# A change to a kernel

A Trainium2 kernel in raw Bass for eight cores. Each change is traced through the code before it is run; then its result is given, and at the end why.

## The inputs

From the reference program:

~~~python
D_MODEL = 2048
BATCH = 4
SEQ = 4096
DEPTH = 1
POOL_WIDTH = D_MODEL // 2
POOL_WINDOWS = (2, 4, 8, 16)
N_POOL_GROUPS = len(POOL_WINDOWS)
POOL_GROUP = POOL_WIDTH // N_POOL_GROUPS
CONV_WIDTH = D_MODEL // 2
CONV_KERNEL = 31
D_FF = ((8 * D_MODEL // 3 + 255) // 256) * 256
N_BRANCHES = 2
IN_WIDTH = POOL_WIDTH + 2 * CONV_WIDTH + N_BRANCHES * D_MODEL
FFN_RESIDUAL_WEIGHT = 0.5
EPS = 1e-6
kernel_name = "gated_pool_conformer_macaron_block"
def setup_inputs(seed: int = 0) -> dict:
    key = jax.random.key(seed)
    ks = jax.random.split(key, 24)
    f32 = jnp.float32
    def nrm(k, shape, fan_in, scale=1.0):
        return (jax.random.normal(k, shape, f32) * (scale * fan_in ** -0.5)).astype(f32)
    def gain(k, shape):
        return (1.0 + 0.02 * jax.random.normal(k, shape, f32)).astype(f32)
    L = DEPTH
    return {
        "x": jax.random.normal(ks[0], (BATCH, SEQ, D_MODEL), f32),
        "ffn1_norm": gain(ks[1], (L, D_MODEL)),
        "ffn1_w_in": nrm(ks[2], (L, D_MODEL, 2 * D_FF), D_MODEL),
        "ffn1_w_out": nrm(ks[3], (L, D_FF, D_MODEL), D_FF),
        "mix_norm": gain(ks[4], (L, D_MODEL)),
        "w_in": nrm(ks[5], (L, D_MODEL, IN_WIDTH), D_MODEL),
        "b_in": (0.02 * jax.random.normal(ks[6], (L, IN_WIDTH), f32)).astype(f32),
        "pool_w_grp": nrm(ks[7], (L, N_POOL_GROUPS, POOL_GROUP, POOL_GROUP), POOL_GROUP),
        "pool_scale": gain(ks[8], (L, POOL_WIDTH)),
        "pool_w_proj": nrm(ks[9], (L, POOL_WIDTH, D_MODEL), POOL_WIDTH),
        "conv_dw": nrm(ks[10], (L, CONV_KERNEL, CONV_WIDTH), CONV_KERNEL),
        "conv_b": (0.02 * jax.random.normal(ks[11], (L, CONV_WIDTH), f32)).astype(f32),
        "conv_ln_g": gain(ks[12], (L, CONV_WIDTH)),
        "conv_ln_b": (0.02 * jax.random.normal(ks[13], (L, CONV_WIDTH), f32)).astype(f32),
        "conv_w_proj": nrm(ks[14], (L, CONV_WIDTH, D_MODEL), CONV_WIDTH),
        "w_out": nrm(ks[15], (L, D_MODEL, D_MODEL), D_MODEL),
        "ffn2_norm": gain(ks[16], (L, D_MODEL)),
        "ffn2_w_in": nrm(ks[17], (L, D_MODEL, 2 * D_FF), D_MODEL),
        "ffn2_w_out": nrm(ks[18], (L, D_FF, D_MODEL), D_FF),
        "final_norm": gain(ks[19], (D_MODEL,)),
    }
~~~

## The kernel

This version passes the check below. Parts that the changes do not touch are left out, as marked.

~~~python
from contextlib import ExitStack
import numpy as np
import concourse.bass as bass
import concourse.mybir as mybir
from concourse.bass_utils import run_bass_kernel_spmd
F32 = mybir.dt.float32
BF16 = mybir.dt.bfloat16
AF = mybir.ActivationFunctionType
ALU = mybir.AluOpType
D = 2048
DFF = 5632
NKD = D // 128
NKF = DFF // 128
# ... lines 14 to 17 left out
HALO = 32
WCOL = T + HALO
NT = TOK_CORE // T
POOLW = 1024
CONVW = 1024
# ... lines 23 to 25 left out
RING = 4
NBANK = 8
C_N1 = 0
C_N2 = C_N1 + NKD
# ... lines 30 to 32 left out
C_PSC = C_BIN + INW // 128
# ... lines 34 to 37 left out
C_MASK = C_CVK + 8 * KCONV
# ... lines 39 to 42 left out
HALVES = [(32, 544), (544, 1056)]
# ... lines 44 to 48 left out
CSLOT = [8, 9, 0, 1, 2, 3, 4, 5]
PLAIN = 2
NB = NKF // 2
NGRP = 2
GB = NB // NGRP
class Sig:
    def __init__(self, name):
        self.name, self.h, self.n, self.turns, self.at = name, None, 0, [], {}
    def put(self, key, by=1, turn=0, first=False):
        self.turns.append((turn, -1 if first else len(self.turns), key, by))
        return self.h, by
    def settle(self):
        n = 0
        for turn, _, key, by in sorted(self.turns, key=lambda x: x[:2]):
# ... lines 63 to 68 left out
class Bank:
    def __init__(self, took):
        self.took, self.held, self.at = took, set(), {}
        self.rewind()
    def rewind(self):
        self.nxt, self.uses = 0, [0] * NBANK
    def give(self, key, d):
        self.at[key] = (d, self.uses[d])
        self.uses[d] += 1
    def before(self, key):
        d, t = self.at[key]
        return self.took[d]["turn", t - 1] if t else None
# ... lines 81 to 84 left out
        self.nxt = (d + 1) % NBANK
        self.at[key] = (d, self.uses[d])
# ... lines 87 to 91 left out
    def put(self, key, part=None, first=False):
        d, t = self.at[key]
        return self.took[d].put((key, part), 1, t, first)
    def read(self, key, part=None):
        return self.took[self.at[key][0]][key, part]
class Counting:
    def matmul(self, *a, **k):
        return self
# ... lines 100 to 103 left out
def emit_program(nc, st, dr):
    def sb(name, shape, dt):
        return st.enter_context(nc.sbuf_tensor(name, shape, dt))
    H = sb("H", [128, NKD, WCOL], BF16)
    BIG = sb("BIG", [128, NPG * PG], F32)
# ... lines 109 to 118 stand in the diff
    banks = [st.enter_context(nc.psum_tensor(f"bank{i}", [128, 512], F32)) for i in range(NBANK)]
    ACTB = BIG[:].bitcast(BF16).rearrange("p (c w) -> p c w", w=WCOL)
    GC = BIG[:, 0:20 * PG].rearrange("p (c w) -> p c w", w=WCOL)
# ... lines 122 to 124 left out
    BIGX = BIG[:].rearrange("p (c w) -> p c w", w=WCOL)
    FLAT = BIG[:].bitcast(BF16)
# ... lines 127 to 132 stand in the diff
    sigs = []
    def sig(name):
        sigs.append(Sig(name))
        return sigs[-1]
# ... lines 137 to 139 left out
    s_prod = sig("products_done")
    s_sum = sig("ones_products_done")
    s_sq, s_h, s_h_even = sig("square_done"), sig("h_written"), sig("h_even_written")
    s_acc, s_acc2 = sig("acc_added"), sig("acc2_added")
    s_root, s_rs = sig("root_done"), sig("inverse_root_done")
# ... lines 145 to 150 stand in the diff
    s_gate, s_merge = sig("gate_sigmoid"), sig("merged")
    s_mean, s_cen, s_lnsq, s_lnr, s_lnn, s_cn = (sig("mean_kept"), sig("centred"), sig("ln_square"),
                                                sig("ln_inverse_root"), sig("ln_scaled"), sig("ln_silu"))
    s_lnroot = sig("ln_root")
    s_ld = {k: sig(f"loaded_{k}") for k in [f"xs{i}" for i in range(4)] + [f"xb{i}" for i in range(22)]
# ... lines 156 to 160 left out
    B = Bank(s_took)
# ... lines 162 to 169 left out
    def uslot(s):
        return BIG[:, (20 + 4 * s) * PG:(24 + 4 * s) * PG].rearrange("p (c w) -> p c w", w=WCOL)
# ... lines 172 to 177 stand in the diff
            full = f == (0, 1)
            self.n, self.nq = (264, 2) if full else (512, 1)
            self.width = self.n * self.nq
            self.base = (0, 528) if full else (32, 544)
        def cols(self, h, q):
            lo = self.base[h] + q * self.n
            return slice(lo, lo + self.n)
        def whole(self, h):
            return slice(self.base[h], self.base[h] + self.width)
        def tmp(self, h, q):
            return slice(h * 528 + q * self.n, h * 528 + q * self.n + self.n)
        def own(self, q):
            return slice(q * self.n, q * self.n + self.n)
# ... lines 191 to 196 stand in the diff
        return pieces[i] if len(pieces) == 3 else (i * 528, i * 528 + 512)
    def home4(j):
        return XS[:, j % 4, :], f"xs{j % 4}"
    def home_hx(j):
# ... lines 201 to 203 left out
    def home_last(j):
# ... lines 205 to 207 left out
    def home_n(j):
# ... lines 209 to 213 left out
    loads, load_no = [], {}
    def w_blocks(wt, nkc, c0, row0=0, key=None):
        load_no[key] = len(loads)
        for kb in range(0, nkc, 16):
            loads.append((wt, row0 + kb, min(16, nkc - kb), c0))
    for tile in range(NT):
        for half in (1, 2):
            for g in range(NGRP):
                for b in range(g * GB, (g + 1) * GB):
# ... lines 223 to 229 stand in the diff
                w_blocks("w_in", NKD, POOLW + b * 256)
                w_blocks("w_in", NKD, POOLW + CONVW + b * 256)
# ... lines 232 to 246 left out
    def tensor(e):
        B.rewind()
        load = {"n": 0}
        def slot():
            n = load["n"]
            load["n"] += 1
            e.wait_ge(*s_ring[n % RING][n])
            return n, ring[n % RING]
# ... lines 255 to 257 left out
        def product(key, nkc, rhs, pieces, ready=None):
            dst = [[B.deal((key, m, i)) for i in range(len(pieces))] for m in range(2)]
            for kb in range(0, nkc, 16):
                nk = min(16, nkc - kb)
                n, w = slot()
                if ready is not None:
                    ready(kb + nk)
                for m in range(2):
                    if kb == 0:
                        for d in dst[m]:
                            free(d)
                    for kc in range(nk):
                        k = kb + kc
                        for (lo, hi), d in zip(pieces, dst[m]):
                            ins = e.matmul(banks[d][:, 0:hi - lo], w[:, kc, m * 128:(m + 1) * 128], rhs(k)[:, lo:hi],
                                           start=(k == 0), stop=(k == nkc - 1))
                    ins.then_inc(*s_prod.put((key, m) if kb + nk == nkc else (key, m, kb)))
                s_prod.put(("slot", n), 0)
        def streamed(key, rhs, pieces, ks, chunk, mid=None):
# ... lines 277 to 309 left out
        def ffn_plain(f, pieces, ready, mid, after0=None):
            for b in range(PLAIN):
                if b == 0:
                    streamed((f, "g", 0), rhs_h, pieces, range(NKD), ready, mid)
                else:
                    product((f, "g", b), NKD, rhs_h, pieces)
# ... lines 316 to 331 stand in the diff
                e.wait_ge(*B.read((key, "X"), "y"))
# ... lines 333 to 341 stand in the diff
            for s, (b, kind, q) in enumerate(hv.steps(g)):
                key = (f, b, kind, q)
                for r, d in roles(key, s % 2, base).items():
                    B.give((key, r), d)
                if q == 0:
                    held[b, kind] = (*slot(), (2 * b + (kind == "u")) % 2)
                n, w, p = held[b, kind]
# ... lines 349 to 383 stand in the diff
                if b == 0:
                    streamed((x, "a", 0), rhs_h, pieces, range(NKD), lambda k: e.wait_ge(*s_h[x, k]), mid)
# ... lines 386 to 393 left out
            def pool_mix(g):
                def ready(k):
# ... lines 396 to 460 left out
        for n, (wt, k0, nk, c0) in enumerate(loads):
# ... lines 462 to 465 left out
    def sync(e):
        xT, outT = dr["xT"], dr["outT"]
        def load_input(t, home, j, key):
            x, h = home(j)
            if t == 0:
                src, dst = rows(xT, j)[:, 0:WCOL], x[:, 0:WCOL]
            else:
                src, dst = rows(xT, j)[:, HALO + t * T:HALO + (t + 1) * T], x[:, HALO:WCOL]
            e.dma_start(out=dst, in_=src).then_inc(*s_ld[h].put((key, j), 16))
        def load(name, home, j, key, lo=HALO):
            x, h = home(j)
            e.dma_start(out=x[:, lo:WCOL], in_=rows(dr[name], j)[:, lo:WCOL]).then_inc(*s_ld[h].put((key, j), 16))
        def store(name, home, j, key, lo=HALO):
# ... lines 479 to 484 left out
        def out_stage(key, name, home, pieces, again, lo=HALO, ahead=4, side=None, read=None):
            for cb in range(8):
                for j in (2 * cb, 2 * cb + 1):
                    e.wait_ge(*added(key, j, len(pieces) - 1))
                    store(name, home, j, key, lo)
                for j in (2 * cb, 2 * cb + 1):
                    if j + ahead < NKD:
                        if read is not None:
                            e.wait_ge(*read(j))
                        e.wait_ge(*s_st[home(j)[1]][key, j])
                        again(j + ahead)
                if side is not None:
                    side(cb)
        def ffn(t, half, source, name, pieces, lo, first):
# ... lines 499 to 511 left out
        for t in range(NT):
            pieces = pieces_of(t)
            lo = pieces[0][0]
            f = (t, 1)
            if t:
                e.wait_ge(*s_prod[(((0, 2), "y", 1), 7), 1])
                load_input(t, home_n, 0, (f, "n"))
                e.wait_ge(*s_sq[(0, 2), 15])
                for j in (12, 13):
                    e.wait_ge(*s_st[home_hx(j + 2)[1]][((0, 2), "y", 1), j + 2])
                    load_input(t, home_n, j, (f, "n"))
                for j in range(4):
                    e.wait_ge(*s_xn[f, 12 + j])
                    load("x4", home4, j, "fin")
                for j in range(NKD):
                    e.wait_ge(*s_fin[0, j])
                    out(home4, j, 0, home4(j)[1])
                    if j + 4 < NKD:
                        e.wait_ge(*s_so[home4(j)[1]][0, j])
# ... lines 531 to 548 left out
            e.wait_ge(*s_prod[((x, "y"), 7), 1])
            for j in range(12):
                e.wait_ge(*s_st[home4(j)[1]][(x, "y"), j])
# ... lines 552 to 554 left out
            if t < NT - 1:
                for j in range(2):
                    e.wait_ge(*last_stored(y0, j))
                    load("x4", home_hx, j, y1)
                for j in range(2):
                    e.wait_ge(*last_stored(y0, 2 + j))
                    load_input(t + 1, home_hn, j, (f, "next"))
                e.wait_ge(*s_act[f, NB - 1])
                for j in range(1, 12):
                    load_input(t + 1, home_n, j, ((t + 1, 1), "n"))
                def side(cb):
                    for j in (2 * cb, 2 * cb + 1):
                        if j + 2 < NKD:
                            e.wait_ge(*s_h[(t + 1, 1), j])
                            load_input(t + 1, home_hn, j + 2, (f, "next"))
                out_stage(y1, "x4", home_hx, HALVES, lambda j: load("x4", home_hx, j, y1), ahead=2, side=side,
                          read=lambda j: s_sq[f, j])
            else:
# ... lines 573 to 575 left out
                e.wait_ge(*s_act[f, NB - 1])
# ... lines 577 to 595 left out
    def scalar(e):
        def feed(key, j, x, n, prev, gain=None, hkey=None):
            t = n % 4
            if prev is not None:
                e.wait_ge(*prev)
            lo = WCOL - x.shape[1]
            e.activation(out=TMP[t][:, 0:x.shape[1]], in_=x, func=AF.Square).then_inc(*s_sq.put((key, j)))
            if gain is not None:
                e.activation(out=H[:, j, lo:WCOL], in_=x, func=AF.Copy, scale=cst(gain + j)).then_inc(
                    *s_h.put((hkey, j)))
        def roots(key, n, lo0, dst, at=None):
            cuts = [(1024, 1056), (0, 352), (352, 512), (512, 704), (704, 1024)] if lo0 == 0 else [
                (32, 288), (288, 544), (544, 800), (800, 1056)]
            for lo, hi in cuts:
# ... lines 610 to 619 left out
                e.activation(out=dst[:, lo:hi], in_=banks[d][:, off:off + hi - lo], func=AF.Sqrt, bias=cst(C_EPS),
                             scale=1.0 / n).then_inc(*B.put(bkey, ("root", lo)))
        def ffn_in(f, pieces, hook=None):
            hv = Halves(f)
            roots(f, D, pieces[0][0], RS)
            for b in range(PLAIN):
                for m in range(2):
                    for i in range(len(pieces)):
                        a, z = tl(pieces, i)
                        tt = TMP[(2 * b + m) % 4]
                        e.wait_ge(*B.read(((f, "g", b), m, i)))
# ... lines 631 to 633 left out
                    hook()
            e.wait_ge(*s_xn[f, "all"])
# ... lines 636 to 647 stand in the diff
                if r is None:
                    e.wait_ge(*B.read((key, "XY"[m]), "c"))
                    e.activation(out=tt, in_=tt, func=AF.Silu).then_inc(*s_silu.put((f, b, m, h, q)))
                else:
                    d, _ = B.at[key, r]
                    e.activation(out=tt, in_=banks[d][:, 0:hv.n], func=AF.Silu).then_inc(*B.put((key, r), "silu"))
            prev = None
# ... lines 655 to 695 stand in the diff
            roots(x, D, lo0, RS)
            def sigmoid(out, key, m, i, n, col):
                d, _ = B.at[key, m, i]
                e.activation(out=out, in_=banks[d][:, 0:n], func=AF.Sigmoid, bias=cst(col)).then_inc(
                    *B.put((key, m, i)))
            for b in range(4):
                if b >= 2:
                    for m in range(2):
                        j = 2 * b + m
                        e.wait_ge(*s_prod[(x, "a", b), m])
                        for i, (lo, hi) in enumerate(pieces):
                            d, _ = B.at[(x, "a", b), m, i]
# ... lines 708 to 811 left out
        for j in range(NKD):
            x, h = home_n(j)
            e.wait_ge(*s_ld[h][((0, 1), "n"), j])
# ... lines 815 to 817 left out
        for t in range(NT):
# ... lines 819 to 821 left out
            if t:
                def fin():
                    roots(("fin", 0), D, HALO, ACC)
# ... lines 825 to 839 stand in the diff
                        x, h = home_hn(j)
# ... lines 841 to 849 stand in the diff
            def __init__(self, acc, s, key, sqkey, lo, done, tmps):
                self.acc, self.s, self.key, self.sqkey, self.lo, self.done = acc, s, key, sqkey, lo, done
                self.tmps, self.k, self.fed = tmps, 0, 0
            def flush(self):
                lo, n = self.lo, WCOL - self.lo
                while self.k < self.fed:
                    j = self.k
                    if j:
                        in0 = TMP[self.tmps(0)][:, 0:n] if j == 1 else self.acc[:, lo:WCOL]
                        e.wait_ge(*s_sq[self.sqkey, j])
                        if j > 1:
                            e.wait_ge(*self.s[self.key, j - 1])
                        e.tensor_tensor(out=self.acc[:, lo:WCOL], in0=in0, in1=TMP[self.tmps(j)][:, 0:n],
                                        op=ALU.add).then_inc(*self.s.put((self.key, j)))
                        if j == 1:
                            self.s.put((self.key, 0), 0)
                    else:
                        e.wait_ge(*s_sq[self.sqkey, 0])
                    self.k += 1
                    if self.k == NKD:
                        self.s.put(self.done, 0)
# ... lines 871 to 913 left out
        def ffn_operands(f, pieces, gain):
# ... lines 915 to 927 left out
            def order(b, kind):
                for _ in range(share.get((b, kind), 0)):
                    scaled(left.pop(0))
                if (b, kind) == (PLAIN - 1, "u"):
                    e.wait_ge(*s_xn[f, "all"])
                    for name, out, in0, in1, op in (
# ... lines 934 to 936 left out
                        e.tensor_tensor(out=out[:, :, 0:hv.width], in0=in0, in1=in1, op=op).then_inc(
                            *s_op.put((f, name)))
                    weight_sums((f, PLAIN, "g"), "cbaed")
            def rest():
                e.wait_ge(*s_prod[(f, "u", PLAIN - 1), 1])
                for name, k, c in (("S6", 0, R), ("S7", 8, L)):
# ... lines 943 to 962 stand in the diff
            parts = ["cbaed"] if hv.nq == 1 else ["cba", "ed"]
            def difference(key, m):
                _, b, kind, q = key
                r = "XY"[m]
                d, _ = B.at[key, r]
                sn = SN[1 + m][:, hv.own(q)]
                e.wait_ge(*s_prod[key, 7 - m])
                if kind == "g":
                    out = TMP[(2 * b + m) % 4][:, hv.tmp(m, q)]
                    if q == 0 and m == 0:
                        e.wait_ge(*s_act[f, b - 2])
# ... lines 974 to 978 left out
            def product(key, m, h):
                _, b, kind, q = key
                e.tensor_tensor(out=ACTB[:, (2 * b + m) % (2 * GB), hv.cols(h, q)], in0=SN[1 + m][:, hv.own(q)],
                                in1=TMP[(2 * b + m) % 4][:, hv.tmp(h, q)], op=ALU.mult).then_inc(
                                    *s_act.put((f, b, m, h, q)))
            def finish(key):
                _, b, kind, q = key
                for m in range(2):
                    difference(key, m)
                    if kind == "u":
                        e.wait_ge(*B.read((key, "XY"[m]), "c"))
                        e.wait_ge(*s_silu[f, b, m, m, q])
                        product(key, m, m)
                if kind == "u" and q == hv.nq - 1:
                    s_act.put((f, b), 0)
                    hook(b)
# ... lines 995 to 1006 stand in the diff
                    nb, nkind, _ = steps[s + hv.nq - q]
                    weight_sums((f, nb, nkind), parts[q])
                if kind == "u":
                    for m in range(2):
                        e.wait_ge(*B.read((key, "BD"[m]), ("c12", "c21")[m]))
                        e.wait_ge(*B.read(((f, b, "g", q), "BD"[m]), "silu"))
                        product(key, m, 1 - m)
                prev = key
            finish(prev)
        def out_stage(key, home, pieces, scale, acc, loaded, side=None):
            for cb in range(8):
                if acc is not None:
                    acc.flush()
                for m in range(2):
                    j = 2 * cb + m
                    x, h = home(j)
                    e.wait_ge(*s_prod[(key, cb), m])
                    e.wait_ge(*s_ld[h][loaded, j])
                    for i, (a, z) in enumerate(pieces):
                        d, _ = B.at[(key, cb), m, i]
                        e.scalar_tensor_tensor(out=x[:, a:z], in0=banks[d][:, 0:z - a], scalar=scale, in1=x[:, a:z],
                                               op0=ALU.mult, op1=ALU.add).then_inc(*B.put(((key, cb), m, i)))
                    if acc is not None:
# ... lines 1030 to 1035 stand in the diff
            x = ("x", t)
            lo0 = pieces[0][0]
            cv = {"n": 0, "ready": 0, "t": 0.0}
            pe = {"t": 0.0}
            steps = {k: sum(max(hi - lo, 60) / 2400.0 + 0.0022 for lo, hi in p)
# ... lines 1041 to 1232 left out
        for j in range(NKD):
            x, h = home_n(j)
            if j % 2 == 0:
                e.wait_ge(*s_ld[h][((0, 1), "n"), j])
                e.tensor_scalar(out=H[:, j, :], in0=x[:, 0:WCOL], scalar1=cst(C_N1 + j), scalar2=None,
                                op0=ALU.mult).then_inc(*s_h_even.put(((0, 1), j)))
# ... lines 1239 to 1241 left out
        def ffn(f, pieces, gain, home, acc, side, hook):
            order, rest = ffn_operands(f, pieces, gain)
            ffn_plain(f, pieces, order)
# ... lines 1245 to 1260 stand in the diff
            f = (t, 1)
            def hook(b):
# ... lines 1263 to 1266 left out
                elif b <= PLAIN + 8:
                    if b == PLAIN + 1:
                        e.wait_ge(*s_rs[("fin", 0), 800])
                    for j in (2 * (b - PLAIN) - 2, 2 * (b - PLAIN) - 1):
                        x, h = home4(j)
                        e.wait_ge(*s_ld[h]["fin", j])
# ... lines 1273 to 1276 left out
            out_stage((x, "y"), home4, HALVES, 1.0, Acc(ACC, s_acc, x, x, HALO, (t, 2), lambda j: j % 4), x)
            f = (t, 2)
            if t < NT - 1:
                sn = Acc(ACC2, s_acc2, "side", (f, "next"), HALO, (t + 1, 1), lambda j: 2 + j % 2)
                def side(cb):
                    sn.flush()
                    sn.fed = 2 * cb + 2
                    if cb == 7:
                        sn.flush()
                ffn(f, HALVES, C_N3, home_hx, Acc(ACC, s_acc, f, f, HALO, ("fin", t), lambda j: j % 2), side,
                    lambda b: None)
            else:
                ffn(f, HALVES, C_N3, home_last, Acc(ACC, s_acc, f, f, HALO, ("fin", t), lambda j: j % 4), None,
                    lambda b: None)
        inverse(("fin", NT - 1), HALO, ACC)
        e.wait_ge(*s_rs[("fin", NT - 1), 800])
        for j in list(range(4, NKD)) + list(range(4)):
            if j < 4:
                e.wait_ge(*s_ld[f"xb{j}"]["last", j])
# ... lines 1296 to 1332 left out
    def put(col, vec):
        n = vec.shape[0] // 128
        c[:, col:col + n] = vec.reshape(n, 128).T
# ... lines 1336 to 1396 left out
~~~

## The check

Each version is built for the chip and then run in the instruction-level simulator with its race detector on. The run must end, and the outputs must be finite and agree with the reference within bounds. A version can fail by a data race, a semaphore race, a deadlock, NaN or inf, wrong values, a read of memory that it has not written, or a refusal by the build. The simulator fills memory that was never written with NaN and refuses most reads of bytes that still belong to an earlier tile. The race detector takes semaphore waits and drains, with what follows from them, as order. Queue order serves between TensorE's matmuls and transposes, except in the row-tile case below; on another engine it does not order a compute instruction's write after an earlier compute instruction's read, whatever the distance. It also counts as data races, when nothing orders them, two engines on one PSUM bank and 32-partition quadrant, reads included; two matmuls from different row tiles of one tiling mode into one bank and quadrant; and two Pool instructions in which different Q7 cores both read or both write the same 16 partitions, the cores being counted from each operand's start partition. A wait on an engine's compute instruction covers its earlier compute instructions. Most reads of SBUF or PSUM bytes last written under another tensor's name are refused, padding included.

## Change 1, to the kernel above

~~~diff
--- before.py
+++ after.py
@@ -109,10 +109,11 @@
     SG = sb("SG", [128, 8 * PG], F32)
     CST = sb("CST", [128, NCST], F32)
     ONES = sb("ONES", [128, 128], F32)
-    TMP = [sb(f"TMP{i}", [128, WCOL], F32) for i in range(4)]
-    RS = sb("RS", [128, WCOL], F32)
+    TMPS = sb("TMP", [128, 4, WCOL], F32)
+    TMP = [TMPS[:, i, :] for i in range(4)]
+    RSA = sb("RS", [128, 2, WCOL], F32)
+    RS, ACC2 = RSA[:, 0, :], RSA[:, 1, :]
     ACC = sb("ACC", [128, WCOL], F32)
-    ACC2 = sb("ACC2", [128, WCOL], F32)
     GH = sb("GH", [128, 8, HALO], F32)
     UH = sb("UH", [128, 8, 16], F32)
     ring = [sb(f"ring{i}", [128, 16, 256], BF16) for i in range(RING)]
@@ -127,6 +128,9 @@
     XN = ACTB[:, 6:22, :]
     E1, E2, E3 = [FLAT[:, (22 + 4 * i) * WCOL:(26 + 4 * i) * WCOL].rearrange("p (k w) -> p k w", w=528)
                   for i in range(3)]
+    TMPB = TMPS[:].rearrange("p c w -> p (c w)").bitcast(BF16).rearrange("p (k w) -> p k w", w=528)
+    RSB = RSA[:].rearrange("p c w -> p (c w)").bitcast(BF16).rearrange("p (k w) -> p k w", w=528)
+    OE = [(TMPB[:, 0:8, :], TMPB[:, 8:16, :], RSB), (E1, E2, E3)]
     WS = [[FLAT[:, 34 * WCOL + (3 * p + i) * 1024:34 * WCOL + (3 * p + i + 1) * 1024].rearrange(
         "p (k c) -> p k c", c=128) for i in range(3)] for p in range(2)]
     SN = [BIG[:, (40 + i) * PG:(41 + i) * PG] for i in range(3)]
@@ -145,6 +149,7 @@
     s_silu, s_act = sig("silu_done"), sig("act_written")
     s_xn, s_op, s_copied, s_ws = (sig("ffn_input_normalised"), sig("operand_summed"), sig("operand_copied"),
                                   sig("weights_summed"))
+    s_less = sig("snapshot_subtracted")
     s_fin = sig("final_norm_done")
     s_norm, s_gsig, s_glu, s_gh = sig("input_normalised"), sig("glu_sigmoid"), sig("glu_done"), sig("glu_halo_kept")
     s_conv, s_pw, s_u, s_uh = sig("conv_done"), sig("pool_window"), sig("pool_input"), sig("pool_halo_kept")
@@ -172,6 +177,8 @@
     def ptile(s):
         return BIG[:, (28 + 4 * s) * PG:(32 + 4 * s) * PG].rearrange("p (c w) -> p c w", w=WCOL)
     def added(key, j, i):
+        if len(key) == 3 and j >= 2:
+            return B.read(((key, j // 2, Halves(key[0]).nq - 1), "XY"[j % 2]), "c")
         return B.read(((key, j // 2), j % 2, i))
     class Halves:
         def __init__(self, f):
@@ -191,6 +198,8 @@
         def steps(self, g):
             return [(b, kind, q) for b in range(max(PLAIN, g * GB), (g + 1) * GB) for kind in "gu"
                     for q in range(self.nq)]
+        def out_steps(self):
+            return [(cb, q) for cb in range(1, 8) for q in range(self.nq)]
     def roles(key, p, base):
         return {r: (base + 4 * p + i) % NBANK for i, r in enumerate("BDXY")}
     def tl(pieces, i):
@@ -223,7 +232,7 @@
                     w_blocks(f"ffn{half}_w_in", NKD, b * 256, 0, ((tile, half), b, "g"))
                     w_blocks(f"ffn{half}_w_in", NKD, DFF + b * 256, 0, ((tile, half), b, "u"))
                 for cb in range(8):
-                    w_blocks(f"ffn{half}_w_out", 2 * GB, cb * 256, 2 * GB * g)
+                    w_blocks(f"ffn{half}_w_out", 2 * GB, cb * 256, 2 * GB * g, (((tile, half), "y", g), cb))
             if half == 2:
                 continue
             for b in range(4):
@@ -316,16 +325,20 @@
                 product((f, "u", b), NKD, rhs_h, pieces)
                 if b == 0 and after0 is not None:
                     after0()
+        def terms(key, r, wt, rhs, n, start, stop, name):
+            d, _ = B.at[key, r]
+            nk = wt.shape[1]
+            for k in range(nk):
+                ins = e.matmul(banks[d][:, 0:n], wt[:, k, :], rhs(k), start=(start and k == 0),
+                               stop=(stop and k == nk - 1), skip_group_check=True)
+            ins.then_inc(*s_prod.put((key, name)))
+        def free_role(key, r):
+            if B.before((key, r)) is not None:
+                e.wait_ge(*B.before((key, r)))
         def ffn_seven(f, g):
             hv = Halves(f)
             base = B.nxt
             held = {}
-            def seven(key, r, wt, rhs, start, stop, name):
-                d, _ = B.at[key, r]
-                for k in range(8):
-                    ins = e.matmul(banks[d][:, 0:hv.n], wt[:, k, :], rhs(k), start=(start and k == 0),
-                                   stop=(stop and k == 7), skip_group_check=True)
-                ins.then_inc(*s_prod.put((key, name)))
             def tail(key):
                 b, kind, q = key[1:]
                 n, w, p = held[b, kind]
@@ -333,9 +346,9 @@
                 e.wait_ge(*s_ws[f, b, kind, "e"])
                 if (b, kind, g) == (PLAIN, "g", 0):
                     e.wait_ge(*s_op[f, "S7"])
-                seven(key, "X", w[:, 8:16, 0:128], lambda k: H[:, 8 + k, hv.cols(0, q)], False, True, 7)
+                terms(key, "X", w[:, 8:16, 0:128], lambda k: H[:, 8 + k, hv.cols(0, q)], hv.n, False, True, 7)
                 e.wait_ge(*s_ws[f, b, kind, "d"])
-                seven(key, "Y", w[:, 0:8, 128:256], lambda k: H[:, k, hv.cols(1, q)], False, True, 6)
+                terms(key, "Y", w[:, 0:8, 128:256], lambda k: H[:, k, hv.cols(1, q)], hv.n, False, True, 6)
                 if q == hv.nq - 1:
                     s_prod.put(("slot", n), 0)
             prev = None
@@ -349,35 +362,98 @@
                 first = s < hv.nq and g == 0
                 if first:
                     e.wait_ge(*s_op[f, "S4"])
-                if B.before((key, "D")) is not None:
-                    e.wait_ge(*B.before((key, "D")))
-                seven(key, "D", w[:, 8:16, 128:256], lambda k: E3[:, k, hv.own(q)], True, False, 4)
+                free_role(key, "D")
+                terms(key, "D", w[:, 8:16, 128:256], lambda k: E3[:, k, hv.own(q)], hv.n, True, False, 4)
                 if first:
                     e.wait_ge(*s_op[f, "S3"])
-                if B.before((key, "B")) is not None:
-                    e.wait_ge(*B.before((key, "B")))
-                seven(key, "B", w[:, 0:8, 0:128], lambda k: E2[:, k, hv.own(q)], True, False, 3)
+                free_role(key, "B")
+                terms(key, "B", w[:, 0:8, 0:128], lambda k: E2[:, k, hv.own(q)], hv.n, True, False, 3)
                 if prev is not None:
                     tail(prev)
                 e.wait_ge(*B.read((key, "B"), "m3"))
                 e.wait_ge(*s_ws[f, b, kind, "c"])
                 if first:
                     e.wait_ge(*s_copied[f, "B22"])
-                seven(key, "B", WS[p][0], lambda k: H[:, 8 + k, hv.cols(1, q)], False, True, 5)
+                terms(key, "B", WS[p][0], lambda k: H[:, 8 + k, hv.cols(1, q)], hv.n, False, True, 5)
                 e.wait_ge(*B.read((key, "D"), "x"))
                 e.wait_ge(*s_ws[f, b, kind, "b"])
                 if first:
                     e.wait_ge(*s_copied[f, "B11"])
-                seven(key, "D", WS[p][1], lambda k: H[:, k, hv.cols(0, q)], False, True, 2)
+                terms(key, "D", WS[p][1], lambda k: H[:, k, hv.cols(0, q)], hv.n, False, True, 2)
                 e.wait_ge(*s_ws[f, b, kind, "a"])
-                seven(key, "X", WS[p][2], lambda k: E1[:, k, hv.own(q)], False, False, 1)
+                terms(key, "X", WS[p][2], lambda k: E1[:, k, hv.own(q)], hv.n, False, False, 1)
                 prev = key
             tail(prev)
+            B.nxt = (base + 4 * (len(hv.steps(g)) % 2)) % NBANK
         def ffn_out(f, g, pieces):
+            y = (f, "y", g)
+            hv = Halves(f)
+            S1, S3, S4 = OE[g]
             def ready(k):
                 e.wait_ge(*s_act[f, g * GB + k // 2 - 1])
-            for cb in range(8):
-                product(((f, "y", g), cb), 2 * GB, lambda k: ACTB[:, k, :], pieces, ready if cb == 0 else None)
+            product((y, 0), 2 * GB, lambda k: ACTB[:, k, :], pieces, ready)
+            base = B.nxt
+            held = {}
+            def more(key, r, m, h, name):
+                cb, q = key[1:]
+                terms(key, r, held[cb, 6][1][:, 0:2 * GB - 16, m * 128:(m + 1) * 128],
+                      lambda k: ACTB[:, 16 + k, hv.cols(h, q)], hv.n, False, True, name)
+            def tail(key):
+                cb, q = key[1:]
+                more(key, "X", 0, 0, "11")
+                more(key, "Y", 1, 1, "22")
+                if q == hv.nq - 1:
+                    s_prod.put(("slot", held[cb, 6][0]), 0)
+            prev = None
+            for s, (cb, q) in enumerate(hv.out_steps()):
+                key = (y, cb, q)
+                p = cb % 2
+                for r, d in roles(key, s % 2, base).items():
+                    B.give((key, r), d)
+                if q == 0:
+                    held[cb, 16] = slot()
+                n, w = held[cb, 16]
+                if s == 0:
+                    e.wait_ge(*s_op[y, "S4"])
+                free_role(key, "D")
+                terms(key, "D", w[:, 8:16, 128:256], lambda k: S4[:, k, hv.own(q)], hv.n, True, False, 4)
+                if s == 0:
+                    e.wait_ge(*s_op[y, "S3"])
+                free_role(key, "B")
+                terms(key, "B", w[:, 0:8, 0:128], lambda k: S3[:, k, hv.own(q)], hv.n, True, False, 3)
+                if prev is not None:
+                    tail(prev)
+                e.wait_ge(*B.read((key, "B"), "m3"))
+                e.wait_ge(*s_ws[y, cb, "c"])
+                terms(key, "B", WS[p][0], lambda k: ACTB[:, 8 + k, hv.cols(1, q)], hv.n, False, False, 5)
+                e.wait_ge(*B.read((key, "D"), "x"))
+                e.wait_ge(*s_ws[y, cb, "b"])
+                terms(key, "D", WS[p][1], lambda k: ACTB[:, k, hv.cols(0, q)], hv.n, False, False, 2)
+                e.wait_ge(*s_ws[y, cb, "a"])
+                if s == 0:
+                    e.wait_ge(*s_op[y, "S1"])
+                terms(key, "X", WS[p][2], lambda k: S1[:, k, hv.own(q)], hv.n, False, False, 1)
+                if q == 0:
+                    held[cb, 6] = slot()
+                e.wait_ge(*B.read((key, "B"), "c12"))
+                more(key, "B", 0, 1, "12")
+                e.wait_ge(*B.read((key, "D"), "c21"))
+                more(key, "D", 1, 0, "21")
+                e.wait_ge(*B.read((key, "X"), "y"))
+                e.wait_ge(*s_ws[y, cb, "e"])
+                if s == 0:
+                    e.wait_ge(*s_op[y, "S7"])
+                terms(key, "X", w[:, 8:16, 0:128], lambda k: ACTB[:, 8 + k, hv.cols(0, q)], hv.n, False, False, 7)
+                e.wait_ge(*s_ws[y, cb, "d"])
+                if s == 0:
+                    e.wait_ge(*s_op[y, "S6"])
+                terms(key, "Y", w[:, 0:8, 128:256], lambda k: ACTB[:, k, hv.cols(1, q)], hv.n, False, False, 6)
+                if q == hv.nq - 1:
+                    s_prod.put(("slot", n), 0)
+                prev = key
+            tail(prev)
+            s_prod.put(((y, 7), 1), 0)
+            B.nxt = (base + 4 * (len(hv.out_steps()) % 2)) % NBANK
         def mixer(t, pieces, mid):
             x = ("x", t)
             for b in range(4):
@@ -636,12 +712,18 @@
             e.wait_ge(*s_prod[(f, "u", PLAIN - 1), 1])
             e.copy(out=H[:, 8:16, hv.whole(1)], in_=XN[:, 8:16, hv.whole(1)]).then_inc(*s_copied.put((f, "B22")))
             e.copy(out=H[:, 0:8, hv.whole(0)], in_=XN[:, 0:8, hv.whole(0)]).then_inc(*s_copied.put((f, "B11")))
+        def snap(hv, key, r, part, sn, scale=1.0):
+            d, _ = B.at[key, r]
+            e.activation(out=SN[sn][:, hv.own(key[-1])], in_=banks[d][:, 0:hv.n], func=AF.Copy,
+                         scale=scale).then_inc(*B.put((key, r), part))
+        def x_to_y(hv, key):
+            if B.before((key, "Y")) is not None:
+                e.wait_ge(*B.before((key, "Y")))
+            dx, dy = B.at[key, "X"][0], B.at[key, "Y"][0]
+            e.activation(out=banks[dy][:, 0:hv.n], in_=banks[dx][:, 0:hv.n], func=AF.Copy).then_inc(
+                *B.put((key, "X"), "y"))
         def ffn_seven(f, g):
             hv = Halves(f)
-            def snap(key, r, part, sn):
-                d, _ = B.at[key, r]
-                e.activation(out=SN[sn][:, hv.own(key[3])], in_=banks[d][:, 0:hv.n], func=AF.Copy).then_inc(
-                    *B.put((key, r), part))
             def gate(key, m, h, r=None):
                 b, q = key[1], key[3]
                 tt = TMP[(2 * b + m) % 4][:, hv.tmp(h, q)]
@@ -655,41 +737,60 @@
             for b, kind, q in hv.steps(g):
                 key = (f, b, kind, q)
                 e.wait_ge(*s_prod[key, 3])
-                snap(key, "B", "m3", 0)
+                snap(hv, key, "B", "m3", 0)
                 if prev is not None and prev[2] == "g":
                     gate(prev, 0, 0)
                     gate(prev, 1, 1)
                 e.wait_ge(*s_prod[key, 5])
                 if prev is not None:
                     e.wait_ge(*(B.read((prev, "Y"), "c") if prev[2] == "g" else s_act[f, prev[1], 1, 1, prev[3]]))
-                snap(key, "B", "c12", 1)
+                snap(hv, key, "B", "c12", 1)
                 if kind == "g":
                     if q == 0:
                         e.wait_ge(*s_act[f, b - 2])
                     gate(key, 0, 1, "B")
                 e.wait_ge(*s_prod[key, 2])
-                snap(key, "D", "c21", 2)
+                snap(hv, key, "D", "c21", 2)
                 if kind == "g":
                     gate(key, 1, 0, "D")
                 e.wait_ge(*s_prod[key, 1])
-                if B.before((key, "Y")) is not None:
-                    e.wait_ge(*B.before((key, "Y")))
-                dx, dy = B.at[key, "X"][0], B.at[key, "Y"][0]
-                e.activation(out=banks[dy][:, 0:hv.n], in_=banks[dx][:, 0:hv.n], func=AF.Copy).then_inc(
-                    *B.put((key, "X"), "y"))
+                x_to_y(hv, key)
                 prev = key
         def y_of(key):
             return (key, "y") if key[0] == "x" else (key, "y", 1)
-        def out_stage(key, home, pieces, gain, hkey, lo=HALO, side=None):
+        def finished(key, cb, home, pieces, gain, hkey, lo, side):
+            for j in (2 * cb, 2 * cb + 1):
+                x, _ = home(j)
+                e.wait_ge(*added(y_of(key), j, len(pieces) - 1))
+                n = j if side is None else 4 * cb + j % 2
+                back = 4 if side is None else 2
+                feed(key, j, x[:, lo:WCOL], n, s_acc[key, j - back] if j >= back else None, gain, hkey)
+            if side is not None:
+                side(cb)
+        def out_stage(key, home, pieces, gain, hkey, lo=HALO):
             for cb in range(8):
-                for j in (2 * cb, 2 * cb + 1):
-                    x, _ = home(j)
-                    e.wait_ge(*added(y_of(key), j, len(pieces) - 1))
-                    n = j if side is None else 4 * cb + j % 2
-                    back = 4 if side is None else 2
-                    feed(key, j, x[:, lo:WCOL], n, s_acc[key, j - back] if j >= back else None, gain, hkey)
-                if side is not None:
-                    side(cb)
+                finished(key, cb, home, pieces, gain, hkey, lo, None)
+        def ffn_out(f, g, home=None, pieces=None, gain=None, hkey=None, lo=HALO, side=None):
+            y = (f, "y", g)
+            hv = Halves(f)
+            prev = None
+            for cb, q in hv.out_steps():
+                key = (y, cb, q)
+                e.wait_ge(*s_prod[key, 3])
+                snap(hv, key, "B", "m3", 0)
+                e.wait_ge(*s_prod[key, 5])
+                if prev is not None:
+                    e.wait_ge(*s_less[prev, 1])
+                snap(hv, key, "B", "c12", 1, -0.5)
+                e.wait_ge(*s_prod[key, 2])
+                snap(hv, key, "D", "c21", 2, -0.5)
+                e.wait_ge(*s_prod[key, 1])
+                x_to_y(hv, key)
+                if g == NGRP - 1 and q == 0:
+                    finished(f, cb - 1, home, pieces, gain, hkey, lo, side)
+                prev = key
+            if g == NGRP - 1:
+                finished(f, 7, home, pieces, gain, hkey, lo, side)
         def mixer(t, pieces):
             x = ("x", t)
             lo0 = pieces[0][0]
@@ -825,15 +926,17 @@
                 ffn_in(f, pieces, fin)
             else:
                 ffn_in(f, pieces)
-            for g in range(NGRP):
-                ffn_seven(f, g)
-            out_stage(f, home4, pieces, C_N2, ("x", t), lo)
+            ffn_seven(f, 0)
+            ffn_out(f, 0)
+            ffn_seven(f, 1)
+            ffn_out(f, 1, home4, pieces, C_N2, ("x", t), lo)
             mixer(t, pieces)
             out_stage(("x", t), home4, HALVES, C_N3, (t, 2))
             f = (t, 2)
             ffn_in(f, HALVES)
-            for g in range(NGRP):
-                ffn_seven(f, g)
+            ffn_seven(f, 0)
+            ffn_out(f, 0)
+            ffn_seven(f, 1)
             if t < NT - 1:
                 def side(cb):
                     for j in (2 * cb, 2 * cb + 1):
@@ -841,9 +944,9 @@
                         e.wait_ge(*s_ld[h][(f, "next"), j])
                         feed((f, "next"), j, x[:, HALO:WCOL], 2 + j % 2,
                              s_acc2["side", j - 2] if j >= 2 else None, C_N1, (t + 1, 1))
-                out_stage(f, home_hx, HALVES, None, None, side=side)
+                ffn_out(f, 1, home_hx, HALVES, side=side)
             else:
-                out_stage(f, home_last, HALVES, None, None)
+                ffn_out(f, 1, home_last, HALVES)
         roots(("fin", NT - 1), D, HALO, ACC)
     def vector(e):
         class Acc:
@@ -943,20 +1046,37 @@
                     e.tensor_tensor(out=H[:, k:k + 8, c], in0=XN[:, k:k + 8, L], in1=XN[:, k:k + 8, R],
                                     op=ALU.add).then_inc(*s_op.put((f, name)))
             return order, rest
-        def weight_sums(pair, which):
-            f, n = pair[0], load_no[pair]
-            w, p = ring[n % RING], (2 * pair[1] + (pair[2] == "u")) % 2
+        def weight_sums(key, which):
+            n = load_no[key]
+            if len(key) == 3:
+                f, b, kind = key
+                w, p, last = ring[n % RING], (2 * b + (kind == "u")) % 2, Halves(f).nq - 1
+                if b == GB:
+                    free = ((f, "y", 0), 6 + (kind == "u"), last)
+                else:
+                    free = (f, b - 1, kind, last) if b > PLAIN else None
+            else:
+                (f, _, g), cb = key
+                w, p, last = ring[n % RING], cb % 2, Halves(f).nq - 1
+                free = (key[0], cb - 2, last) if cb > 2 else (f, (g + 1) * GB - 1, "gu"[p], last)
             a11, a12, a21, a22 = w[:, 0:8, 0:128], w[:, 8:16, 0:128], w[:, 0:8, 128:256], w[:, 8:16, 128:256]
             e.wait_ge(*s_ring[n % RING][n])
             for c in which:
                 out, in0, in1, op = {"c": (WS[p][0], a11, a12, ALU.add), "b": (WS[p][1], a21, a22, ALU.add),
                                      "a": (WS[p][2], a11, a22, ALU.add), "e": (a12, a12, a22, ALU.subtract),
                                      "d": (a21, a21, a11, ALU.subtract)}[c]
-                if c == "c" and pair[1] > PLAIN:
-                    e.wait_ge(*s_prod[(f, pair[1] - 1, pair[2], Halves(f).nq - 1), 1])
+                if c == "c" and free is not None:
+                    e.wait_ge(*s_prod[free, 1])
                 if c == "e":
-                    e.wait_ge(*s_ws[(*pair, "a")])
-                e.tensor_tensor(out=out, in0=in0, in1=in1, op=op).then_inc(*s_ws.put((*pair, c)))
+                    e.wait_ge(*s_ws[(*key, "a")])
+                e.tensor_tensor(out=out, in0=in0, in1=in1, op=op).then_inc(*s_ws.put((*key, c)))
+        def share(key, hv):
+            e.wait_ge(*B.read((key, "B"), "m3"))
+            if B.before((key, "X")) is not None:
+                e.wait_ge(*B.before((key, "X")))
+            dx, dd = B.at[key, "X"][0], B.at[key, "D"][0]
+            e.tensor_tensor(out=banks[dx][:, 0:hv.n], in0=banks[dd][:, 0:hv.n], in1=SN[0][:, hv.own(key[-1])],
+                            op=ALU.add).then_inc(*B.put((key, "D"), "x", True))
         def ffn_seven(f, g, hook):
             hv = Halves(f)
             steps = hv.steps(g)
@@ -995,12 +1115,7 @@
             prev = None
             for s, (b, kind, q) in enumerate(steps):
                 key = (f, b, kind, q)
-                e.wait_ge(*B.read((key, "B"), "m3"))
-                if B.before((key, "X")) is not None:
-                    e.wait_ge(*B.before((key, "X")))
-                dx, dd = B.at[key, "X"][0], B.at[key, "D"][0]
-                e.tensor_tensor(out=banks[dx][:, 0:hv.n], in0=banks[dd][:, 0:hv.n], in1=SN[0][:, hv.own(q)],
-                                op=ALU.add).then_inc(*B.put((key, "D"), "x", True))
+                share(key, hv)
                 if prev is not None:
                     finish(prev)
                 if s + hv.nq - q < len(steps):
@@ -1030,6 +1145,81 @@
                         acc.fed = j + 1
                 if side is not None:
                     side(cb)
+            if acc is not None:
+                acc.flush()
+        def ffn_out(f, g, home, pieces, acc, side):
+            y = (f, "y", g)
+            hv = Halves(f)
+            steps = hv.out_steps()
+            S1, S3, S4 = OE[g]
+            L, R = hv.whole(0), hv.whole(1)
+            a, z = ACTB[:, 0:8, :], ACTB[:, 8:16, :]
+            def quarter(key, r, m, h, name):
+                cb, q = key[1:]
+                d, _ = B.at[key, r]
+                x, _ = home(2 * cb + m)
+                c = hv.cols(h, q)
+                e.wait_ge(*s_prod[key, name])
+                if h == m:
+                    e.wait_ge(*s_less[key, m])
+                e.scalar_tensor_tensor(out=x[:, c], in0=banks[d][:, 0:hv.n], scalar=0.5, in1=x[:, c],
+                                       op0=ALU.mult, op1=ALU.add).then_inc(*B.put((key, r), "c"))
+            def finish(key):
+                quarter(key, "X", 0, 0, "11")
+                quarter(key, "Y", 1, 1, "22")
+                if acc is not None and key[2] == hv.nq - 1:
+                    acc.fed = 2 * key[1] + 2
+            e.wait_ge(*s_act[f, (g + 1) * GB - 1])
+            for name, out, in0, in1, op in (("S4", S4, z[:, :, L], a[:, :, L], ALU.subtract),
+                                            ("S3", S3, a[:, :, R], z[:, :, R], ALU.subtract),
+                                            ("S1", S1, a[:, :, L], z[:, :, R], ALU.add)):
+                e.tensor_tensor(out=out[:, :, 0:hv.width], in0=in0, in1=in1, op=op).then_inc(*s_op.put((y, name)))
+            weight_sums((y, 1), "cba")
+            for m in range(2):
+                x, h = home(m)
+                e.wait_ge(*s_prod[(y, 0), m])
+                e.wait_ge(*s_ld[h][y, m])
+                for i, (lo, hi) in enumerate(pieces):
+                    d, _ = B.at[(y, 0), m, i]
+                    e.scalar_tensor_tensor(out=x[:, lo:hi], in0=banks[d][:, 0:hi - lo], scalar=0.5, in1=x[:, lo:hi],
+                                           op0=ALU.mult, op1=ALU.add).then_inc(*B.put(((y, 0), m, i)))
+            if acc is not None:
+                acc.fed = 2
+            weight_sums((y, 1), "ed")
+            prev = None
+            for s, (cb, q) in enumerate(steps):
+                key = (y, cb, q)
+                share(key, hv)
+                if prev is not None:
+                    finish(prev)
+                if s == 0:
+                    for name, out, in0, in1 in (("S7", z[:, :, L], z[:, :, L], z[:, :, R]),
+                                                ("S6", a[:, :, R], a[:, :, L], a[:, :, R])):
+                        e.tensor_tensor(out=out, in0=in0, in1=in1, op=ALU.add).then_inc(*s_op.put((y, name)))
+                if cb < 7:
+                    weight_sums((y, cb + 1), "cbaed" if hv.nq == 1 else ("cba", "ed")[q])
+                if acc is not None and q == 0:
+                    acc.flush()
+                    if cb > 1 and side is not None:
+                        side(cb - 2)
+                for m in range(2):
+                    x, h = home(2 * cb + m)
+                    c = hv.cols(m, q)
+                    e.wait_ge(*s_ld[h][y, 2 * cb + m])
+                    e.wait_ge(*B.read((key, "BD"[m]), ("c12", "c21")[m]))
+                    e.tensor_tensor(out=x[:, c], in0=SN[1 + m][:, hv.own(q)], in1=x[:, c], op=ALU.add).then_inc(
+                        *s_less.put((key, m)))
+                quarter(key, "B", 0, 1, "12")
+                quarter(key, "D", 1, 0, "21")
+                prev = key
+            if g == 0:
+                weight_sums((f, GB, "g"), "cba")
+            finish(prev)
+            if g == 0:
+                weight_sums((f, GB, "g"), "ed")
+            if side is not None:
+                side(6)
+                side(7)
             if acc is not None:
                 acc.flush()
         def mixer(t, pieces):
@@ -1245,16 +1435,10 @@
             rest()
             for g in range(NGRP):
                 ffn_seven(f, g, hook)
-                def between(cb):
-                    if cb == 6:
-                        weight_sums((f, GB, "g"), "cba")
-                    elif cb == 7:
-                        weight_sums((f, GB, "g"), "ed")
-                y = (f, "y", g)
                 if g == 0:
-                    out_stage(y, home4, pieces, 0.5, None, y, between)
+                    ffn_out(f, g, home4, pieces, None, None)
                 else:
-                    out_stage(y, home, pieces, 0.5, acc, y, side)
+                    ffn_out(f, g, home, pieces, acc, side)
         for t in range(NT):
             pieces = pieces_of(t)
             lo = pieces[0][0]
~~~

### Trace

1. The hunks in order:
 - Buffers: TMP0–3 become views of `TMPS`; RS and ACC2 become views of `RSA`.
 - `TMPB`, `RSB` and `OE` give operand homes for the second product: TMP/RS/ACC2 for g=0, `(E1, E2, E3)` for g=1.
 - `s_less` is new. `added` gets a branch for three-part keys, and `out_steps` is new.
 - `w_blocks` for w_out gets keys.
 - TensorE: `seven` becomes `terms`; `ffn_out` now runs a seven-product scheme over cb 1–7.
 - ScalarE: `snap` and `x_to_y` are lifted out; a new `ffn_out` writes SN[0..2].
 - VectorE: `weight_sums` takes a second key form and writes WS in the out stage; `share` is lifted out; a new `ffn_out` writes OE, sums in place in ACTB, and adds quarters into x.
 - The drivers call the new functions and `between` is removed. No hunk lies inside `sync`.

2. Shapes. TMPS holds 4*1056 = 4224 fp32, or 8448 bf16 = 16*528, so `TMPB` has 16 rows. RSA holds 2112 fp32 = 4224 bf16 = 8*528, so `RSB` has 8 rows. S1, S3 and S4 need eight rows each, which matches. The total space does not change.

3. Does g=0 overwrite TMP, RS or ACC2 while they are in use? VectorE first runs `e.wait_ge(*s_act[f, (g + 1) * GB - 1])`, with GB = 11. This is its own last product, and a wait covers the engine's earlier instructions: the TMP readers and the RS readers in the normalisation. ScalarE's silu writes to TMP precede those products through `s_silu` and "silu". In g=1, ScalarE's gate first writes TMP after `s_prod[key, 5]`, a matmul issued after the last S1 and S3 reads. Closed.

4. Weight slots. w_out takes 22 rows, so two blocks per cb: 16 and 6. `load_no` names the first. At step cb VectorE sums cb+1's block; its ring slot is the one of cb-1's first block (n-4), which term 6 of that column (for cb 0, `product`) releases with `s_prod.put(("slot", n), 0)`. WS parity is cb%2, and "c" waits for `s_prod[free, 1]`, with free = cb-2, or the last "g"/"u" step for cb 1 and 2. Term 1 is the last WS reader of a step. "e" rewrites a12 and "d" a21 in place: "e" waits for "a", terms 4 and 3 read a22 and a11, and the raw a12 and a21 go only to VectorE's own sums. For (f, 11, "g") the parity is 22%2 = 0 and free is cb 6. Closed.

5. Can the three engines block each other? First step, cb=1: TensorE's term 4 needs S4 and term 3 needs S3, both issued by VectorE before anything that waits on this step. ScalarE copies "m3", VectorE runs `share`, TensorE does 5 after "c" and "m3", then 2 after "x", then 1. Terms 12 and 21 wait for the column's second weight block and for ScalarE's snapshots. Terms 7 and 6 wait for "e" and "d", issued after cb 0's additions, and for S7 and S6, issued after `share`.
 A middle step, cb=4: VectorE's `finish` waits for names "11" and "22" of cb=3, issued in `tail(prev)` after terms 4 and 3 of cb=4. ScalarE feeds cb=3 after `x_to_y`, whose term 1 needs sums made in step 3. VectorE's `acc.flush` then needs those squares (j up to 7). Feeding j=6 needs `s_acc` 2, flushed in step 3. With two q steps, "cba" and "ed" for the next column are split over q=0 and q=1, before their uses.
 Last step: TensorE issues the final `tail`, then VectorE finishes, and ScalarE runs `finished(f, 7, ...)`. No cycle in the printed lines.

6. Snapshots. ScalarE writes SN[0] at "m3" of the next step after `share` read it: TensorE's term 2 waited for "x", and ScalarE waited for `s_prod[key, 2]`. SN[1] and SN[2] wait for `s_less[prev, 1]`. The factor -0.5 makes x lose half of the snapshot, of which X still holds term 3 and Y term 4, added later with 0.5. PSUM reads and writes here go from ScalarE and VectorE only, one PSUM input each, except `share`, which takes one PSUM input and one SBUF input. Legal.

7. In-place ACTB sums. S7 needs z[L] free of readers. Term 5 reads z[R] and term 2 reads a[L], both left unchanged. The raw z[L] and a[R] are read by `product((y, 0))` on TensorE, and `share` at s=0 waits for "m3", hence for term 3, issued after that product. Closed.

8. Does anything else use E1–E3, WS or SN in the g=1 out stage? Before the change `ffn_seven` was the only printed user, and it ended at `s_act[f, NB - 1]`. SYNC still has, for f = (t, 2) with t < NT - 1:
 `e.wait_ge(*s_act[f, NB - 1])`
 `for j in range(1, 12): load_input(t + 1, home_n, j, ((t + 1, 1), "n"))`.
 These 11 DMAs start once activation block 21 is written, which is when the new g=1 `ffn_out` begins. T = 1056-32 = 1024 and a core has 4*4096/8 = 2048 tokens, so NT = 2 and t=0 takes this branch.

9. Where do these 11 loads land? The body of `home_n` is left out, so the place is derived from capacity. The slots of `s_ld` include xs0–3 and xb0–21. GC is 20*PG wide and CSLOT reaches 9, so ten rows of WCOL and PG = 528; SN at pages 40–42 then lies in BIGX rows 20 and 21. ACTB's 22 bf16 rows fill BIGX rows 0–10, which TensorE reads to the end of the out stage. E1–E3 start at bf16 row 22 and end at 34: BIGX rows 11–16. WS runs from bf16 row 34 over 6144 elements: rows 17–19. XS is in use by `home_hx` and `home_hn`. That leaves exactly rows 11–21, eleven rows, for eleven loads. Even the four rows of XS would not hold eleven.

10. Follow it. VectorE passes its `s_act[f, 21]` wait and writes S4 into E3, S3 into E2 and S1 into E1; it then writes WS, and ScalarE writes SN. SYNC, past the same semaphore value, writes x rows of the next tile into the same bytes. No printed wait in `sync` names `s_op`, `s_ws`, `s_less` or a late `s_prod` before the eleven loads. Nothing orders the DMA writes against the VectorE writes or TensorE's reads of S1, S3, S4. The old out stage did not touch those rows, so the old wait sufficed. The unchanged wait is now too early.

11. The last tile also keeps `e.wait_ge(*s_act[f, NB - 1])` before left-out loads to `home_last`; the lines do not show where, so nothing rests on it.

12. Weighing. Shapes, rings, banks and progress close. The eleven early loads meet the new g=1 operands on every schedule, in tile 0's second feed-forward, and no ordering exists. Corrupted sums would follow from the same cause, but the race detector should report the unordered accesses first. Forecast: a data race between SYNC's input loads and the operands in E1–E3, WS or SN.

Verdict before the run: it fails with a data race (chance of passing: 5 in 100).

### Result

The version failed with a data race.

~~~text
RaceCondition: Single-core race (core 0)
WRITE(BIG) without proper synchronization with prior op WRITE(BIG) that updates s_loaded_xb11 to 64, but this WRITE only waited on s_loaded_xb11 >= 48. The prior op is SDMA packets on HWDGE queue of SP (qSPDynamicHW) engines 0,1,2,3,4,5,6,7,8,9,10,11,12,13,14,15 (#173 on engine 0).
Prior Instruction I-30270 :  SP DMACopy out=[dt.float32@BIG_set+11648:[[23232, 128], [1, 1024]]] in=[dt.float32@xT_set+267296:[[2080, 128], [1, 1024]]] queue=qSPDynamicHW mode=Copy oob_is_err=True cce_op=AluOpType.bypass single_packet=False ant_dge_precooked=True  update:S[s_loaded_xb11]+=16
Current Instruction I-40260 : DVE TensorTensor out=[dt.bfloat16@BIG_set+23232:[[46464, 128], [528, 8], [1, 512]]] in=[dt.bfloat16@BIG_set+32:[[46464, 128], [1056, 8], [1, 512]], dt.bfloat16@BIG_set+8992:[[46464, 128], [1056, 8], [1, 512]]] op=AluOpType.add  update:S[s_operand_summed]++1
~~~

## Trying a fix

Steps 8 to 10 found it: I-30270 is the j=1 load into row 11 (xb11, 11*1056+32), I-40260 the S1 sum into E1 at 22*1056. The eleven loads belong after the last product. The last tile's left-out loads likely collide alike, so its g=1 stage stays plain.

~~~diff
--- before.py
+++ after.py
@@ -178,5 +178,5 @@
         return BIG[:, (28 + 4 * s) * PG:(32 + 4 * s) * PG].rearrange("p (c w) -> p c w", w=WCOL)
     def added(key, j, i):
-        if len(key) == 3 and j >= 2:
+        if len(key) == 3 and j >= 2 and key != ((NT - 1, 2), "y", 1):
             return B.read(((key, j // 2, Halves(key[0]).nq - 1), "XY"[j % 2]), "c")
         return B.read(((key, j // 2), j % 2, i))
@@ -393,4 +393,8 @@
                 e.wait_ge(*s_act[f, g * GB + k // 2 - 1])
             product((y, 0), 2 * GB, lambda k: ACTB[:, k, :], pieces, ready)
+            if y == ((NT - 1, 2), "y", 1):
+                for cb in range(1, 8):
+                    product((y, cb), 2 * GB, lambda k: ACTB[:, k, :], pieces)
+                return
             base = B.nxt
             held = {}
@@ -592,5 +596,6 @@
             if t:
                 e.wait_ge(*s_prod[(((0, 2), "y", 1), 7), 1])
-                load_input(t, home_n, 0, (f, "n"))
+                for j in range(12):
+                    load_input(t, home_n, j, (f, "n"))
                 e.wait_ge(*s_sq[(0, 2), 15])
                 for j in (12, 13):
@@ -636,7 +641,4 @@
                     e.wait_ge(*last_stored(y0, 2 + j))
                     load_input(t + 1, home_hn, j, (f, "next"))
-                e.wait_ge(*s_act[f, NB - 1])
-                for j in range(1, 12):
-                    load_input(t + 1, home_n, j, ((t + 1, 1), "n"))
                 def side(cb):
                     for j in (2 * cb, 2 * cb + 1):
@@ -947,5 +949,5 @@
                 ffn_out(f, 1, home_hx, HALVES, side=side)
             else:
-                ffn_out(f, 1, home_last, HALVES)
+                out_stage(f, home_last, HALVES, None, None)
         roots(("fin", NT - 1), D, HALO, ACC)
     def vector(e):
@@ -1201,6 +1203,6 @@
                 if acc is not None and q == 0:
                     acc.flush()
-                    if cb > 1 and side is not None:
-                        side(cb - 2)
+                    if side is not None:
+                        side(cb - 1)
                 for m in range(2):
                     x, h = home(2 * cb + m)
@@ -1219,5 +1221,4 @@
                 weight_sums((f, GB, "g"), "ed")
             if side is not None:
-                side(6)
                 side(7)
             if acc is not None:
@@ -1438,4 +1439,6 @@
                 if g == 0:
                     ffn_out(f, g, home4, pieces, None, None)
+                elif f == (NT - 1, 2):
+                    out_stage((f, "y", g), home, pieces, 0.5, acc, (f, "y", g))
                 else:
                     ffn_out(f, g, home, pieces, acc, side)
~~~

SYNC now loads the rows after the last `s_prod` and VectorE's last quarters. A hidden deadlock goes too: ScalarE at cb=2 waited for `s_acc2["side", 0]`, which VectorE added only at cb=3, after a share needing ScalarE's next snapshot; `side(cb - 1)` adds it at cb=2. Seven of eight output groups keep the seven products. The risks are the left-out lines and faults in later stages that the first stop hid. Chance of passing: 66 in 100.

The patched version passed the check.

The run confirms that the patch cures the race; the patched version was not run on a chip. The deadlock that the forecast describes never showed in a run, and its hunk was not tested alone. The eleven loads no longer overlap the output stage. The plain g = 1 stage of the last tile rests on left-out loads to `home_last`, a guess, and gives up one of eight seven-product groups.

## Why change 1 failed

The rule is the code's own: a DMA into rows that another engine uses as scratch needs a semaphore wait behind the last use. Before the change the g = 1 output stage used none of the E rows, so the wait on `s_act` sufficed. A chip is harmed too: whichever write lands second destroys an operand or the next tile's input, and the Trainium skill's overview calls unsynchronised access to the same memory a real hazard.

The trace in hindsight. Steps 8 to 10 decided it, from the code. The message confirms row 11 for j = 1; the other ten rows rest on step 9's capacity argument.

False steps:
- Step 5, "No cycle in the printed lines": in (0, 2), ScalarE's `side(1)` waits for `s_acc2["side", 0]`, which VectorE adds in step cb = 3, after `share` waits for ScalarE's "m3" of cb = 3. That is a deadlock by the code, which no run showed; the patched version calls `side(cb - 1)`, which adds it in step cb = 2.
- Step 5, "Feeding j=6 needs `s_acc` 2, flushed in step 3": `s_acc` 2 is flushed in step 2, where `fed` is 4. In (0, 2), where `side` is given, `back` is 2, so feeding j = 6 needs `s_acc` 4, and that one is flushed in step 3.
- Step 6, "from ScalarE and VectorE only": TensorE's terms write these banks too, and `share` is no exception, since `quarter` also takes one PSUM and one SBUF input.
- Step 8, "the only printed user": `weight_sums((f, PLAIN, "g"), "cbaed")` in `ffn_operands` writes WS too.
- Step 12, "progress close": it does not, by the same deadlock.

To carry over. When a stage starts using scratch rows that used to be idle in it, list every DMA that an unchanged wait lets into those rows. When per-column work moves between two engines' loops, recheck that each accumulator is flushed before the other engine's next step needs it.
